# A change to a kernel

A Trainium2 kernel in Tile. Each change is traced through the code before it is run; then its result is given, and at the end why.

## The inputs

From the reference program:

~~~python
D_MODEL = 1024
BATCH = 1
SEQ = 512
DEPTH = 2
DEC_BATCH = 8
DEC_SEQ = 4
PAST_LEN = 4096
PAGE_SIZE = 128
N_AB = (DEPTH + 1) // 2
N_SSD = DEPTH // 2
ML_HEADS = 4
ML_DK = D_MODEL // 16
ML_DV = D_MODEL // 8
ML_QK = ML_HEADS * ML_DK
ML_V = ML_HEADS * ML_DV
GLA_HEADS = 4
GLA_DK = D_MODEL // 16
GLA_DV = D_MODEL // 8
GLA_QK = GLA_HEADS * GLA_DK
GLA_V = GLA_HEADS * GLA_DV
GLA_RANK = 16
GLA_TAU = 16.0
MIX_WIDTH = ML_V + GLA_V
AB_SPLITS = (ML_QK, ML_QK, ML_V, ML_V, ML_HEADS, ML_HEADS,
             GLA_QK, GLA_QK, GLA_V, GLA_V, GLA_RANK)
AB_IN = 2 * ML_QK + 2 * ML_V + 2 * ML_HEADS + 2 * GLA_QK + 2 * GLA_V + GLA_RANK
SSD_INNER = 2 * D_MODEL
SSD_HEADDIM = 64
SSD_HEADS = SSD_INNER // SSD_HEADDIM
SSD_STATE = 128
SSD_GROUPS = 4
SSD_HPG = SSD_HEADS // SSD_GROUPS
SSD_CONV = 4
SSD_CONV_DIM = SSD_INNER + 2 * SSD_GROUPS * SSD_STATE
SSD_IN = SSD_INNER + SSD_CONV_DIM + SSD_HEADS
D_FF = 4 * D_MODEL
CHUNK = 64
DN_ALPHA = (2 * DEPTH) ** 0.25
~~~

The reference program's inputs, by name, type and shape:

~~~text
x_prompt: float32 [1, 512, 1024]
x_sample: float32 [8, 4, 1024]
state_mlstm_C: float32 [1, 8, 4, 64, 128]
state_mlstm_n: float32 [1, 8, 4, 64]
state_mlstm_m: float32 [1, 8, 4]
state_gla_S: float32 [1, 8, 4, 64, 128]
state_ssd_h: float32 [1, 8, 32, 64, 128]
state_ssd_conv: float32 [1, 8, 3, 3072]
ab_w_in: float32 [1, 1024, 3096]
ab_ig_bias: float32 [1, 4]
ab_fg_bias: float32 [1, 4]
ab_ml_norm: float32 [1, 512]
ab_gla_wa2: float32 [1, 16, 256]
ab_gla_ba: float32 [1, 256]
ab_gla_norm: float32 [1, 512]
ab_w_out: float32 [1, 1024, 1024]
ssd_w_in: float32 [1, 1024, 5152]
ssd_conv_w: float32 [1, 4, 3072]
ssd_conv_b: float32 [1, 3072]
ssd_dt_bias: float32 [1, 32]
ssd_a_log: float32 [1, 32]
ssd_d: float32 [1, 32]
ssd_norm: float32 [1, 2048]
ssd_w_out: float32 [1, 2048, 1024]
mlp_w1: float32 [2, 1024, 4096]
mlp_w2: float32 [2, 4096, 1024]
ln_mix_g: float32 [2, 1024]
ln_mix_b: float32 [2, 1024]
ln_mlp_g: float32 [2, 1024]
ln_mlp_b: float32 [2, 1024]
~~~

## The kernel

This version passes the check below. Parts that the changes do not touch are left out, as marked.

~~~python
from contextlib import ExitStack, nullcontext
import numpy as np
import concourse.bass as bass
import concourse.tile as tile
from concourse import mybir
from concourse._compat import with_exitstack
F32 = mybir.dt.float32
F32R = mybir.dt.float32r
U32 = mybir.dt.uint32
AF = mybir.ActivationFunctionType
ALU = mybir.AluOpType
AX = mybir.AxisListType
PSUM = bass.MemoryType.PSUM
P = 128
D = 1024
KT = 8
NP = 512
NB, LS = 8, 4
NS = NB * LS
T = NP + NS
TH = T // 2
PB = NP - TH
HALVES = ((0, TH), (TH, T))
ALPHA = 4.0 ** 0.25
EPS = 1e-5
BIG = 1e38
# ... lines 27 to 32 stand in the diff
    i = np.arange(P)
    c["ident"] = np.eye(P)
# ... lines 35 to 49 left out
    c["smask"] = (s // LS == t // LS) & (s <= t)
# ... lines 51 to 53 left out
    c["seqm"] = (i % 32)[:, None] // LS == np.arange(NB)[None]
    r = np.ones(T); r[NP::LS] = 0
    c["rmask"] = np.broadcast_to(r, (P, T))
# ... lines 57 to 60 left out
    off, cols = {}, []
# ... lines 62 to 69 left out
def _sconsts():
# ... lines 71 to 75 left out
    off, cols, n = {}, [], 0
# ... lines 77 to 82 left out
class WeightStream:
    def __init__(self, tc, raw, hl, bufs):
        self.tc, self.nc, self.raw, self.hl, self.bufs = tc, tc.nc, raw, hl, bufs
        self.blocks, self.tiles, self.done, self.used = [], [], 0, 0
# ... lines 87 to 102 left out
            w = self.raw.tile([P, kt, P], F32, tag="wraw", name="wraw")
            nc.sync.dma_start(out=w, in_=src)
            hi = pool.tile([P, kt, P], F32R, tag="whi", name="whi")
# ... lines 106 to 112 left out
    def next(self):
        look = self.bufs + (self.extra_bufs if self.extra_phase is not None else 0)
        while self.done < len(self.blocks) and len(self.tiles) < self.used + look:
            self._emit()
        t = self.tiles[self.used]
        self.tiles[self.used] = None
        self.used += 1
        return t
@with_exitstack
def trunk_kernel(ctx, tc, a, stages=("ab", "mlp0", "ssd", "mlp1")):
    nc = tc.nc
    V, S, G, TE = nc.vector, nc.scalar, nc.gpsimd, nc.tensor
    cst = ctx.enter_context(tc.tile_pool(name="cst", bufs=1))
    raw = ctx.enter_context(tc.tile_pool(name="raw", bufs=3))
    hl = ctx.enter_context(tc.tile_pool(name="hl", bufs=HLB))
    psd = ctx.enter_context(tc.tile_pool(name="psd", bufs=3, space=PSUM))
    psm = ctx.enter_context(tc.tile_pool(name="psm", bufs=5, space=PSUM))
    def pm(name):
        return psm.tile([P, 512], F32, tag="m", name=name)
# ... lines 132 to 153 left out
    xh = [cst.tile([P, KT, TH], F32R, name=f"xh{h}") for h in range(2)]
    xl = [cst.tile([P, KT, TH], F32R, name=f"xl{h}") for h in range(2)]
    ones = cst.tile([P, P], F32, name="ones")
    V.memset(ones, 1.0)
# ... lines 158 to 160 left out
    def split(hi, lo, src):
        S.copy(hi, src)
        V.tensor_tensor(lo, src, hi.bitcast(F32), ALU.subtract)
    def take_x(pool, bufs=12):
        for h in range(2):
            ws.ahead(h + 1)
            with tc.high_priority():
                for k in range(0, KT, 2):
                    t = pool.tile([P, 2, TH], F32, tag="ft", name="xin", bufs=bufs)
                    nc.sync.dma_start(out=t, in_=a["xT"][h, :, k:k + 2])
                    split(xh[h][:, k:k + 2], xl[h][:, k:k + 2], t)
        ws.ahead(3)
        nc.sync.dma_start(out=lnp, in_=a["lnp"])
    def new_xf(pool, src):
        for h in range(2):
# ... lines 176 to 192 stand in the diff
            ps = pm("psd") if wide[0] and turn[0] % 2 else psd.tile([P, 512], F32, tag="d", name="psd")
        n = kt * 3
        i = 0
        hi, lo = w
# ... lines 197 to 207 stand in the diff
            with tc.high_priority():
                evac(hf, ps[:, :TH])
    def xrhs(k, hf):
        return xh[hf][:, k, :], xl[hf][:, k, :]
    def phase(ntile, rhs, kt, evac, head=0, tail=0, after=None):
        def group(ms):
            wt = [ws.next() for _ in ms]
            for hf in range(2):
                for m, w in zip(ms, wt):
                    dense(w, rhs, kt, hf, lambda h, p, m=m: evac(m, h, p))
                if after is not None and ms[-1] == ntile - 1:
                    after(hf)
        if head:
            group(list(range(head)))
        for m in range(head, ntile - tail):
            group([m])
        if tail:
            group(list(range(ntile - tail, ntile)))
    def residual(first, ln=None):
        def ev(m, hf, ps):
            x = xf[hf][:, m]
            if first:
                V.scalar_tensor_tensor(x, x, ALPHA, ps, ALU.mult, ALU.add)
            else:
                V.tensor_tensor(x, x, ps, ALU.add)
            if ln is not None:
                if m == 1:
                    sums[hf] = ln.tile([P, TH], F32, tag="lns", name="lns", bufs=2)
                    G.tensor_tensor(sums[hf], xf[hf][:, 0], x, ALU.add)
                elif 1 < m < KT - 1:
                    G.tensor_tensor(sums[hf], sums[hf], x, ALU.add)
        return ev
    sums = [None, None]
    def layernorm(hf, i, pool, out=None):
# ... lines 242 to 261 left out
        S.activation(rs, rs, AF.Exp, scale=-0.5)
        for k in range(KT):
            xk, gk, bk = x[:, k], g[:, k:k + 1], b[:, k:k + 1]
# ... lines 265 to 275 left out
    def mlp(l, pool, xp, out):
        for c in range(4):
            hid = {}
            def ev1(m, hf, ps):
# ... lines 280 to 282 left out
                c0, c1 = HALVES[hf]
# ... lines 284 to 287 left out
            def hrhs(k, hf):
                c0, c1 = HALVES[hf]
# ... lines 290 to 296 left out
    def ab(pool):
# ... lines 298 to 309 left out
        selt = pool.tile([P, 4, P], F32, tag="sc", name="selt", bufs=4)
        nc.sync.dma_start(out=selt, in_=a["sel"])
        S.copy(selr, selt)
# ... lines 313 to 319 left out
        n0 = pool.tile([P, 2, NB], F32, name="n0", bufs=1)
        nc.sync.dma_start(out=n0, in_=a["n0"])
# ... lines 322 to 325 left out
        def sc(name, shape=(P, NP)):
            return pool.tile(list(shape), F32, tag="sc", name=name, bufs=4)
        def small(name, shape, tag=None, bufs=1):
            return pool.tile(list(shape), F32, tag=tag or name, name=name, bufs=bufs)
        def rows_bc(r):
            S.copy(rb[0:4], r)
            V.tensor_tensor(rb[32:36], r, rb[0:4].bitcast(F32), ALU.subtract)
        def row_bc(h):
            p = pm("rowbc")
            for j in range(2):
# ... lines 336 to 341 stand in the diff
        def tokmajor(key, h):
            x = fm[key + "v", h]
            if h == 0:
# ... lines 345 to 368 stand in the diff
            x = fm[key][:, c0:c1]
            n1 = min(c1, NP)
            if kind in ("gq", "mk"):
                S.mul(x, ps, 0.125)
            elif kind in ("mo", "gg"):
                S.activation(x, ps, AF.Abs)
                S.activation(x, x, AF.Exp, scale=-1.0)
                S.activation(x, x, AF.Ln, bias=1.0)
                V.scalar_tensor_tensor(x, ps, 0.0, x, ALU.min, ALU.subtract)
# ... lines 378 to 393 stand in the diff
            st = small("bst", [P, 4, 6], bufs=2)
            mv = small("bmv", [P, 4, 2], bufs=2)
            for i in range(4):
                for j in range(i + 1):
                    TE.matmul(num[i], sT[:, i] if j == i else sT[:, (4, 7, 9)[j] + i - j - 1], vt[key][:, j, h, :w],
                              start=j == 0, stop=j == i)
                V.bn_stats(st[:, i], num[i][:, :128])
                V.bn_aggr(mv[:, i], st[:, i])
            mean, var = mv[:, :, 0], mv[:, :, 1]
            f = small("hf", [P, 4], bufs=2)
            nb = small("hb", [P, 4], bufs=2)
            if enm is None:
                S.activation(f, var, AF.Ln, bias=epsc)
                S.activation(f, f, AF.Exp, scale=-0.5)
            else:
                r = small("hr", [P, 4], bufs=2)
                for k in range(2):
                    d = pp[k][:, :260].rearrange("p (i c) -> p i c", i=2)[:, :, 128]
                    V.tensor_tensor(r[:, 2 * k:2 * k + 2], d, enm[:, 2 * k:2 * k + 2], ALU.max)
                    V.scalar_tensor_tensor(r[:, 2 * k:2 * k + 2], d, -1.0, r[:, 2 * k:2 * k + 2], ALU.mult, ALU.max)
                V.reciprocal(r, r)
                V.tensor_tensor(f, r, r, ALU.mult)
                V.tensor_tensor(f, f, var, ALU.mult)
                S.activation(f, f, AF.Ln, bias=epsc)
                S.activation(f, f, AF.Exp, scale=-0.5)
                V.tensor_tensor(f, f, r, ALU.mult)
            V.scalar_tensor_tensor(nb, mean, -1.0, f, ALU.mult, ALU.mult)
# ... lines 421 to 437 stand in the diff
            for q in range(2):
                p = pm("fst")
                for b in range(4):
                    TE.matmul(p[:, :260], kdt[q][:, b], vt[key][:, b, 2 * q:2 * q + 2].rearrange("p e c -> p (e c)"),
                              start=b == 0, stop=b == 3)
                st = pool.tile([P, 130], F32, tag="pst", name="pst", bufs=2)
                for e in range(2):
                    r = slice(64 * e, 64 * e + 64)
                    S.copy(st[r], p[r, 130 * e:130 * e + 130])
                nc.sync.dma_start(out=outs[:, q], in_=st[:, :128])
                if key == "m":
                    nc.sync.dma_start(out=a["p_n"][:, q:q + 1], in_=st[:, 128:129])
        def sample(key, q_, ksT, kstk, w, wl0, cols, den):
            st_in, st_out = a["C0" if key == "m" else "S0"], a["s_C" if key == "m" else "s_S"]
            vs = vraw[key]
            pbd = small("pbd", [P, 4, NS])
            V.tensor_tensor(pbd, ksT[:, None, :].broadcast_to([P, 4, NS]), hmask[:, :, None].broadcast_to([P, 4, NS]), ALU.mult)
            qz = small("qz", [P, 2, 2, NS])
            for q in range(2):
                qw = small("qw", [P, NS])
# ... lines 458 to 473 stand in the diff
                    nb = b1 - b0
# ... lines 475 to 480 stand in the diff
                    V.tensor_tensor(c0[q][:, b0:b1], c0[q][:, b0:b1], uv[:, :, :128], ALU.add)
                    if key == "m":
                        V.tensor_copy(nn[:, b0:b1], uv[:, :, 128])
                if key == "m":
                    nw = small("nw", [P, NB])
                    V.tensor_tensor(nw, n0[:, q], wl0[:, q], ALU.mult)
# ... lines 487 to 514 stand in the diff
                S.activation(f, f, AF.Ln, bias=epsc, scale=1.0 / 128)
                S.activation(f, f, AF.Exp, scale=-0.5)
                V.tensor_tensor(f, f, r, ALU.mult)
            else:
                S.activation(f, var[:, :P], AF.Ln, bias=epsc, scale=1.0 / 128)
                S.activation(f, f, AF.Exp, scale=-0.5)
# ... lines 521 to 527 stand in the diff
            for q in range(2):
                A = ft("A")
                t = ft("lat")
                for hf in range(2):
                    c0, c1 = HALVES[hf]
                    p = pm("la")
                    TE.matmul(p[:, :TH], wa2[:, q * P:(q + 1) * P], gate[:, c0:c1], start=True, stop=True)
                    S.activation(t[:, c0:c1], p[:, :TH], AF.Abs, bias=ba[:, q:q + 1])
                    V.tensor_scalar(A[:, c0:c1], p[:, :TH], ba[:, q:q + 1], 0.0, ALU.add, ALU.min)
                S.activation(t, t, AF.Exp, scale=-1.0)
                S.activation(t, t, AF.Ln, bias=1.0)
# ... lines 539 to 544 stand in the diff
            sst = small("sst", [P, NS], bufs=1)
            gla["sst"] = sst
            A, Q, K = gla["A"], [fm["gq", i] for i in range(2)], [fm["gk", i] for i in range(2)]
            zk = []
            for j in range(2):
                z = pool.tile([P, NP], F32, name=f"zk{j}", bufs=1)
                G.memset(z, 0.0)
                zk.append(z)
            skz = [pool.tile([P, 2, 4, NS], F32, name=f"skz{j}", bufs=1) for j in range(2)]
            for j in range(2):
                G.memset(skz[j], 0.0)
            n = 0
            for q in range(2):
                sT = gla["sT"][q] = pool.tile([P, 2, 10, P], F32, tag="sT", name="sT", bufs=2)
# ... lines 559 to 564 stand in the diff
                        TE.matmul(p[:, b * P:(b + 1) * P], K[q][:, b * P:(b + 1) * P], qm[:, e, b * P:(b + 1) * P],
                                  start=True, stop=True)
                    V.tensor_tensor(sT[:, e, 0:4], p.rearrange("p (b c) -> p b c", b=4),
                                    ident[:, None, :].broadcast_to([P, 4, P]), ALU.mult)
                for L in LEVELS[::-1] + (128, 256):
# ... lines 570 to 573 left out
                    F = sc("F")
                    Fv = F.rearrange("p (n u l) -> p n u l", u=2, l=L)
                    V.tensor_tensor(F.rearrange("p (n c) -> p n c", n=nb), A[q][:, :NP].rearrange("p (n c) -> p n c", n=nb),
                                    Av[:, :, 0, L - 1:L].broadcast_to([P, nb, 2 * L]), ALU.subtract)
# ... lines 578 to 581 left out
                    for e in range(2):
                        V.tensor_tensor(zq[:, :, e].rearrange("p b (n l) -> p b n l", l=L),
                                        Fv[:, :, 1].rearrange("p (b n) l -> p b n l", b=256 // m),
# ... lines 585 to 590 stand in the diff
                            TE.matmul(p[:, 2 * m * b:2 * m * (b + 1)], z[:, 2 * m * b:2 * m * b + P],
                                      zq[:, b].rearrange("p e t -> p (e t)"), start=True, stop=True)
                        pv = p.rearrange("p (b e t) -> p e b t", e=2, t=m)
                        if L < 64:
                            mask = C(f"lv{L}", "p (n l) -> p n l", l=L)[:, None].broadcast_to([P, 4, nb // 4, L])
                            for e in range(2):
                                V.copy_predicated(sT[:, e, 0:4].rearrange("p b (n u l) -> p b n u l", u=2, l=L)[:, :, :, 1],
                                                  mask.bitcast(U32), pv[:, e].rearrange("p b (n l) -> p b n l", l=L))
                        elif L == 64:
                            S.copy(sT[0:64, :, 0:4, 64:], pv[0:64])
                        else:
                            S.copy(sT[:, :, 4:10:5], pv)
                    else:
                        for i in range(2):
                            p = pm("gs")
                            TE.matmul(p, z[:, i * P:(i + 1) * P], zq[:, 0].rearrange("p e t -> p (e t)"), start=True, stop=True)
                            S.copy(sT[:, :, 5 + 2 * i:7 + 2 * i], p.rearrange("p (e b t) -> p e b t", e=2, b=2))
# ... lines 608 to 613 stand in the diff
                kt = pool.tile([P, 4, P], F32, tag="kdt", name="kdt", bufs=2)
                S.copy(kt, p.rearrange("p (b c) -> p b c", b=4))
                gla["kst"].append(kt)
            for L, mk in ((0, "seye"), (1, "sl1"), (2, "sl2")):
                z = skz[L % 2]
                zq = small("szq", [P, 2, NS])
                for q in range(2):
                    As, Qs, Ks = A[q][:, NP:], Q[q][:, NP:], K[q][:, NP:]
                    if L:
                        F = small("sF", [P, NS])
                        Fv = F.rearrange("p (n u l) -> p n u l", u=2, l=L)
                        Asv = As.rearrange("p (n u l) -> p n u l", u=2, l=L)
                        V.tensor_tensor(F.rearrange("p (n c) -> p n c", c=2 * L), As.rearrange("p (n c) -> p n c", c=2 * L),
                                        Asv[:, :, 0, L - 1:L].broadcast_to([P, NS // (2 * L), 2 * L]), ALU.subtract)
# ... lines 628 to 632 left out
                    else:
# ... lines 634 to 639 stand in the diff
                if L:
                    V.copy_predicated(sst, C(mk).bitcast(U32), p[:, :NS])
                else:
                    V.tensor_tensor(sst, p[:, :NS], C(mk), ALU.mult)
        def gla_last(q):
# ... lines 645 to 653 stand in the diff
            kz = small("gkz", [P, 2, 4, NS], bufs=1)
            G.memset(kz, 0.0)
            kstk = small("gkstk", [P, 2, P], bufs=1)
            for q in range(2):
                As = A[q][:, NP:].rearrange("p (b t) -> p b t", t=LS)
                last = As[:, :, LS - 1:LS]
                S.activation(w[:, q], A[q][:, NP:], AF.Exp, scale=1.0 / 16)
                S.activation(wl0[:, q, :, None], last, AF.Exp, scale=1.0 / 16)
                d = small("gdl", [P, NB, LS])
                V.tensor_tensor(d, last.broadcast_to([P, NB, LS]), As, ALU.subtract)
                d = d.rearrange("p b t -> p (b t)")
# ... lines 665 to 674 stand in the diff
            z, t, b = rw[0:4], rw[32:36], rw[64:68]
            V.tensor_copy(z, gate[32:36])
            S.activation(t, z, AF.Abs)
# ... lines 678 to 680 left out
            V.tensor_tensor_scan(out=b, data0=C("rmask")[32:36], data1=t, initial=0.0, op0=ALU.mult, op1=ALU.add)
            uw = pool.tile([P, T], F32, name="uw", bufs=1)
            G.memset(uw, 0.0)
            u = uw[0:4]
            V.tensor_tensor(u, gate[0:4], b, ALU.subtract)
            u1 = z
            V.tensor_copy(u1, u)
            V.tensor_tensor(u1[:, NP::LS], u[:, NP::LS], m0, ALU.max)
            M = t
            V.tensor_scalar(M, C("rmask")[0:4], 1.0, BIG, ALU.subtract, ALU.mult)
            V.tensor_tensor_scan(out=M, data0=M, data1=u1, initial=0.0, op0=ALU.add, op1=ALU.max)
            m = b
            V.tensor_tensor(m, b, M, ALU.add)
            nc.sync.dma_start(out=a["p_m"], in_=m[:, NP - 1:NP])
            ms = small("ms", [4, NB])
            V.tensor_copy(ms, m[:, NP + LS - 1::LS])
            nc.sync.dma_start(out=a["s_m"], in_=ms)
            enm = uw[64:68]
            S.activation(enm, m, AF.Exp, scale=-1.0)
            ml["enm"] = enm
            wl = uw[32:36]
            V.tensor_scalar(wl[:, :NP], u[:, :NP], M[:, NP - 1:NP], None, ALU.subtract)
            Ms = M[:, NP:].rearrange("p (b t) -> p b t", t=LS)
            V.tensor_tensor(wl[:, NP:].rearrange("p (b t) -> p b t", t=LS), u[:, NP:].rearrange("p (b t) -> p b t", t=LS),
                            Ms[:, :, LS - 1:LS].broadcast_to([4, NB, LS]), ALU.subtract)
            S.activation(wl, wl, AF.Exp)
            nM = uw[96:100]
            V.tensor_scalar(nM, M, -1.0, None, ALU.mult)
            nMs = small("nMs", [4, NS])
            wi = small("wi", [4, NB, LS])
            V.tensor_tensor(wi, m0[:, :, None].broadcast_to([4, NB, LS]), Ms, ALU.subtract)
            S.activation(wi, wi, AF.Exp)
            wl0 = pool.tile([4, NB], F32, name="wl0", bufs=1)
# ... lines 714 to 719 stand in the diff
            cols = pool.tile([P, 4, 68], F32, name="cols", bufs=1)
            V.tensor_copy(cols, p.rearrange("p (b c) -> p b c", b=4)[:, :, :68])
            ml["cols"] = cols
            bd = sc("bd")[0:4, :384].rearrange("p (j h t) -> p j h t", j=3, h=4)
            wls = small("wls", [4, NS])
            V.tensor_copy(wls, wl[:, NP:])
            for j, r in enumerate((u[:, NP:], wls, enm[:, NP:])):
                V.tensor_tensor(bd[:, j], r[:, None, :].broadcast_to([4, 4, NS]), i4[0:4, :, None].broadcast_to([4, 4, NS]), ALU.mult)
            p = pm("sc")
            for j in range(2):
                TE.matmul(p[:, 2 * j:2 * j + 2], bd[:, j].rearrange("p h t -> p (h t)"), ones[0:4, 0:2], start=True, stop=True)
            TE.matmul(p[:, 32:64], hstk[0:4], nMs, start=True, stop=True)
            TE.matmul(p[:, 128:256], ones[0:4], bd[:, 2].rearrange("p h t -> p (h t)"), start=True, stop=True)
            for q in range(2):
                TE.matmul(p[:, 64 + 32 * q:96 + 32 * q], hfeat[0:4, q], wi.rearrange("p b t -> p (b t)"), start=True, stop=True)
                TE.matmul(p[:, 4 + 8 * q:12 + 8 * q], hfeat[0:4, q], wl0, start=True, stop=True)
            sv = pool.tile([P, 256], F32, name="sv", bufs=1)
# ... lines 737 to 743 stand in the diff
            if e == 0:
                ml["E"] = pool.tile([P, 2, 10, P], F32, tag="sT", name="E", bufs=2)
            E = ml["E"][:, e]
            for i in range(4):
                u = cols[:, i, h:h + 1]
                V.tensor_scalar(E[:, i], bc[:, i * P:(i + 1) * P], u, 0.0, ALU.add, ALU.min)
                if i < 3:
                    o = (4, 7, 9)[i]
                    S.activation(E[:, o:o + 3 - i].rearrange("p b c -> p (b c)"), bc[:, (i + 1) * P:], AF.Exp, bias=u)
            S.activation(E[:, 0:4], E[:, 0:4], AF.Exp)
            G.affine_select(out=E[:, 0:4], in_=E[:, 0:4], pattern=[[0, 4], [1, P]], compare_op=ALU.is_ge, fill=0.0,
                            base=0, channel_multiplier=-1)
# ... lines 756 to 761 stand in the diff
            V.tensor_tensor(E[:, 0:4], E[:, 0:4], p.rearrange("p (b c) -> p b c", b=4), ALU.mult)
            p = pm("mo1")
            TE.matmul(p[:, :384], kz[:, :P], Q[:, P:NP], start=True, stop=True)
            V.tensor_tensor(E[:, 4:7], E[:, 4:7], p[:, :384].rearrange("p (b c) -> p b c", b=3), ALU.mult)
            p = pm("mo2")
# ... lines 767 to 778 stand in the diff
                kt = pool.tile([P, 4, P], F32, tag="kdt", name="kdt", bufs=2)
# ... lines 780 to 791 stand in the diff
                    V.tensor_scalar(kz[:, q, 2 * q + e], K[q][:, NP:], hm[:, e:e + 1], None, ALU.mult)
                TE.matmul(p[:, :NS], kz[:, q].rearrange("p h t -> p (h t)"), Q[q][:, NP:], start=q == 0, stop=q == 1)
            E = small("sE", [P, NS])
            V.tensor_scalar(E, sv[:, 32:64], sv[:, 0:1], 0.0, ALU.add, ALU.min)
            S.activation(E, E, AF.Exp)
# ... lines 797 to 808 stand in the diff
                dense(w, xrhs, KT, hf, lambda h, p, m=m: evac(m, h, p))
        for m, key in enumerate(order[:-4]):
            if m >= HEAD:
# ... lines 812 to 832 stand in the diff
        con = pool.tile([P, SCONSTS.shape[1]], F32, name="scon", bufs=1)
# ... lines 834 to 840 left out
        for i in range(2):
            t = pool.tile([P, 8, P], F32, name=f"xz{i}", bufs=1)
            G.memset(t, 0.0)
            xz.append(t)
        return con, prm, cv0, xz
    def ssd(pool, ypool, dram, right, ahead, consts):
        conv = ExitStack()
        cpool = conv.enter_context(tc.tile_pool(name="conv", bufs=1, side="right", reuse_waits="tile"))
# ... lines 849 to 860 left out
        rows = pool.tile([P, T], F32, tag="E", name="rows", bufs=2)
        cols = pool.tile([P, 5, 96], F32, name="scols", bufs=1)
        dec = pool.tile([P, 32, 12], F32, name="dec", bufs=1)
# ... lines 864 to 870 left out
                t = pool.tile([P, 4, TQ], F32, tag="fm", name="dtq", bufs=4)
# ... lines 872 to 898 left out
            rm = pool.tile([32, T], F32, tag="fm", name="rm", bufs=4)
# ... lines 900 to 953 left out
        def group(g, Bf, Cf):
# ... lines 955 to 966 left out
            for b in range(5):
                n = P if b < 4 else NS
                tk = slice(b * P, b * P + n)
                E = pool.tile([P, 8, P], F32, tag="E", name="E", bufs=2)
                E = E[:n, :, :n]
# ... lines 972 to 1050 left out
        def ev_z(g, j):
            def ev(hf, ps):
                c0, c1 = HALVES[hf]
# ... lines 1054 to 1096 left out
            Bf = pool.tile([P, T], F32, tag="fm", name="Bf", bufs=4)
            Cf = pool.tile([P, T], F32, tag="fm", name="Cf", bufs=4)
# ... lines 1099 to 1122 left out
        hpool = right.enter_context(tc.tile_pool(name="ssdh", bufs=1, side="right", reuse_waits="tile"))
# ... lines 1124 to 1141 left out
    def ssd_out(Y, yh, sqs, parts, norms, pool, xp, ypool):
# ... lines 1143 to 1145 left out
        yh.append(pool.tile([P, 4, T], F32R, name="yh1", bufs=1))
        parts(1, yh[1], None)
        lows.append(ypool.tile([P, 4, T], F32R, tag="Y", name="yl1", bufs=4))
        parts(1, yh[1], lows[1])
        def add(g):
            res = residual(g == 0)
            def ev(m, hf, ps):
                t = pool.tile([P, TH], F32, tag="ot", name="ot", bufs=2)
                V.tensor_tensor(t, ps, sqs[g, hf], ALU.mult)
                res(m, hf, t)
            return ev
# ... lines 1157 to 1159 left out
        for ms in ([0, 1, 2, 3], [4], [5], [6], [7]):
            wt = [ws.next() for _ in ms]
            for hf in range(2):
                for m, w in zip(ms, wt):
                    for g in range(2):
                        dense(w, rhs, 4, hf, lambda h, p: add(g)(m, h, p), 4 * g)
            if ms[0] == 0:
                norms((2, 3))
                for g in (2, 3):
                    for hf in range(2):
                        for j in range(4):
                            y = Y[g][:, j, slice(*HALVES[hf])]
                            G.tensor_tensor(y, y, sqs[g, hf], ALU.mult)
                    parts(g, lambda j, hf: xh[hf][:, 4 * g - 8 + j], lambda j, hf: xl[hf][:, 4 * g - 8 + j])
        phase(8, xrhs, KT, residual(False, xp), tail=TAIL, after=lambda hf: launch(layernorm(hf, 2, xp)))
# ... lines 1175 to 1177 left out
    while n < len(stages):
        st = stages[n]
        src = spill
        with ExitStack() as stk:
            if st == "ssd":
                right = stk.enter_context(ExitStack())
                ypool = right.enter_context(tc.tile_pool(name="ssdy", bufs=1, side="right", reuse_waits="tile"))
                dram = right.enter_context(tc.tile_pool(name="ssdd", bufs=1, space=bass.MemoryType.DRAM))
                if n == 0:
                    consts = ssd_consts(left.enter_context(tc.tile_pool(name="ssdc", bufs=1, reuse_waits="tile")))
                with tc.tile_pool(name="ssd", bufs=1, reuse_waits="tile") as pool:
                    if n == 0:
                        with tc.tile_pool(name="xin", bufs=1) as p2:
                            take_x(p2, 2)
# ... lines 1192 to 1198 stand in the diff
            xp = stk.enter_context(tc.tile_pool(name=f"x{n}", bufs=1, side="right" if st == "ab" else "left", reuse_waits="tile"))
            new_xf(xp, src)
            order = stk.enter_context(ExitStack())
            order.enter_context(tc.manual_schedule(engines={mybir.EngineType.PE}))
            wide[0] = False
            if st == "ab":
                with tc.tile_pool(name="hlxa", bufs=HLX, reuse_waits="tile") as hlx:
                    ws.lend(hlx, "abo", HLX)
                    phase(8, xrhs, KT, residual(True, xp), tail=TAIL, after=lambda hf: launch(layernorm(hf, 0, xp)))
                n += 1
            elif st == "ssd":
                with tc.tile_pool(name="ssdo", bufs=1, reuse_waits="tile") as pool, \
                        tc.tile_pool(name="hlxs", bufs=2, reuse_waits="tile") as hlx:
# ... lines 1212 to 1215 left out
            if n < len(stages) and stages[n].startswith("mlp"):
                with tc.tile_pool(name=stages[n], bufs=1, reuse_waits="tile") as pool, \
                        tc.tile_pool(name="hlxm" + stages[n], bufs=HLX, reuse_waits="tile") as hlx:
                    ws.lend(hlx, stages[n], HLX)
                    mlp(int(stages[n][3]), pool, xp, a["yT"] if n + 1 == len(stages) else None)
                    if n + 1 < len(stages):
                        ws.lend(None, None, 0)
                        ahead = [(ws.next(), psd.tile([P, 512], F32, tag="d", name="psd") if m < 3 else pm("psd"))
# ... lines 1224 to 1226 left out
                    flush()
# ... lines 1228 to 1244 left out
def layout(i):
# ... lines 1246 to 1253 left out
    sp = dict(mq=(0, 256), mk=(256, 512), mv=(512, 1024), mo=(1024, 1536), mi=(1536, 1540), mf=(1540, 1544),
              gq=(1544, 1800), gk=(1800, 2056), gv=(2056, 2568), gg=(2568, 3080), ga=(3080, 3096))
# ... lines 1256 to 1303 left out
    return dict(y_prompt=y[:NP].reshape(1, NP, D), y_sample=y[NP:].reshape(NB, LS, D),
                p_C=r["p_C"].transpose(1, 0, 2).reshape(1, 1, 4, 64, P), p_n=r["p_n"].T.reshape(1, 1, 4, 64),
                p_m=r["p_m"].reshape(1, 1, 4), p_S=r["p_S"].transpose(1, 0, 2).reshape(1, 1, 4, 64, P),
                s_C=st(r["s_C"]), s_n=r["s_n"].transpose(2, 1, 0).reshape(1, NB, 4, 64),
                s_m=r["s_m"].T.reshape(1, NB, 4), s_S=st(r["s_S"]),
                p_h=r["p_h"].transpose(0, 2, 1).reshape(1, 1, 32, 64, P),
# ... lines 1310 to 1327 left out
~~~

## The check

Each version is built for the chip and then run in the instruction-level simulator with its race detector on. The run must end, and the outputs must be finite and agree with the reference within bounds. A version can fail by a data race, a semaphore race, a deadlock, NaN or inf, wrong values, a read of memory that it has not written, or a refusal by the build. The simulator fills memory that was never written with NaN and refuses most reads of bytes that still belong to an earlier tile. Tile gives a tile its slot at its first write; tiles of one tag take their slots in the order in which the code first writes them, while other ready work may be reordered; a deadlock over slots is found when the kernel is built.

## Change 1, to the kernel above

~~~diff
--- before.py
+++ after.py
@@ -27,6 +27,7 @@
 HLB, HLX = 5, 4
 HEAD, TAIL = 5, 5
 LNW = 8, 24, 50
+W = dict(dec=12, gates=60, sc=12, lev=16, v=8, kd=8, out=20, end=12, c0=20, u=10, s=12, ml=14)
 LEVELS = (64, 32, 16, 8, 4, 2, 1)
 def _consts():
     c = {}
@@ -176,17 +177,25 @@
             xf[h] = pool.tile([P, KT, TH], F32, name=f"xf{h}", bufs=1)
             if src is not None:
                 S.dma_start(out=xf[h], in_=src[h])
-    tasks, last = [], [None]
+    lanes, last = {}, [None]
     turn, wide = [0], [False]
-    def launch(gen):
-        tasks.append([next(gen), gen])
-    def advance():
-        tasks[0][0] = next(tasks[0][1], None)
-        if tasks[0][0] is None:
-            tasks.pop(0)
+    def launch(gen, lane="norm"):
+        lanes.setdefault(lane, []).append([next(gen), gen])
+    def advance(q):
+        q[0][0] = next(q[0][1], None)
+        if q[0][0] is None:
+            q.pop(0)
+    def tick():
+        for q in lanes.values():
+            if q and q[0][0] > 0:
+                q[0][0] -= 1
+            elif q:
+                advance(q)
     def flush():
-        while tasks:
-            advance()
+        while any(lanes.values()):
+            for q in lanes.values():
+                if q:
+                    advance(q)
     def dense(w, rhs, kt, hf, evac, k0=0, ps=None):
         if ps is None:
             turn[0] += 1
@@ -197,11 +206,7 @@
         for k in range(k0, k0 + kt):
             rh, rl = rhs(k, hf)
             for wt, rt in ((hi, rh), (hi, rl), (lo, rh)):
-                if tasks:
-                    if tasks[0][0] == 0:
-                        advance()
-                    else:
-                        tasks[0][0] -= 1
+                tick()
                 last[0] = TE.matmul(ps[:, :TH], wt[:, k, :], rt, start=i == 0, stop=i == n - 1).ins
                 i += 1
         if evac is not None:
@@ -336,6 +341,10 @@
                 TE.matmul(p[:, 256 * j:256 * j + 256], selr[:, h], rb[:, 256 * j:256 * j + 256], start=True, stop=True)
             return p
         gate = ft("gate")
+        ready = set()
+        def need(*keys):
+            while not ready.issuperset(keys):
+                yield 0
         fm = {}
         vt = {}
         vraw = {}
@@ -345,24 +354,29 @@
                 vt[key] = pool.tile([P, 4, 4, 130], F32, tag="vt", name="vt", bufs=2)
                 G.memset(vt[key][:, :, :, 128:], 1.0)
                 vraw[key] = pool.tile([P, 4, NS], F32, tag="vs", name="vs", bufs=1)
+            yield W["v"]
             p = pm("vtr")
             for b in range(4):
                 TE.transpose(p[:, b * P:(b + 1) * P], x[:, b * P:(b + 1) * P], ident)
             S.copy(vt[key][:, :, h, :128], p.rearrange("p (b c) -> p b c", b=4))
             G.tensor_copy(vraw[key][:, h], x[:, NP:])
             if h == 3:
+                yield W["v"]
                 p = pm("vstk")
                 TE.transpose(p[:, :P], vraw[key].rearrange("p h t -> p (h t)"), ident)
                 st = pool.tile([P, 130], F32, tag="vstk", name="vstk", bufs=2)
                 V.memset(st[:, 128:], 1.0)
                 S.copy(st[:, :128], p[:, :P])
                 vraw[key] = st
+                ready.add(key + "vt")
         def evac(m, hf, ps):
             key = order[m]
             c0, c1 = HALVES[hf]
             kind, i = key
             if kind == "gate":
                 S.activation(gate[:, c0:c1], ps, AF.Identity, bias=gbias)
+                if hf == 1:
+                    ready.add(key)
                 return
             if hf == 0:
                 fm[key] = ft(kind)
@@ -378,16 +392,13 @@
                 S.activation(x, x, AF.Exp)
                 if kind == "gg":
                     V.tensor_tensor(x, x, ps, ALU.mult)
-                mx = gla if kind == "gg" else ml
-                cg = mx["cg"][i]
-                G.tensor_tensor(cg[:, c0:n1], cg[:, c0:n1], x[:, :n1 - c0], ALU.mult)
-                if hf == 1:
-                    V.tensor_tensor(mx["y"][:, i], mx["y"][:, i], x[:, PB:], ALU.mult)
             else:
                 S.copy(x, ps)
+            if hf == 1:
+                ready.add(key)
         order = [("gate", 0)] + [(k, i) for k, n in (("gq", 2), ("gk", 2), ("gv", 4), ("mq", 2), ("mk", 2),
                                                      ("mv", 4), ("gg", 4), ("mo", 4)) for i in range(n)]
-        def head_out(key, h, sT, enm=None):
+        def head_out(mx, key, h, sT, enm=None):
             pp = [pm("num"), pm("num")]
             w = 128 if enm is None else 130
             num = [pp[i // 2][:, 130 * (i % 2):130 * (i % 2) + w] for i in range(4)]
@@ -421,17 +432,23 @@
             hn = sc("hn")
             for i in range(4):
                 S.activation(hn[:, i * P:(i + 1) * P], num[i][:, :128], AF.Identity, scale=f[:, i:i + 1], bias=nb[:, i:i + 1])
+            yield
             p = pm("hot")
             for i in range(4):
                 TE.transpose(p[:, i * P:(i + 1) * P], hn[:, i * P:(i + 1) * P], ident)
             cg = ft("cg", NP)
             V.tensor_scalar(cg, p, gn[key][:, h:h + 1], None, ALU.mult)
-            return cg
+            mx["cg"].append(cg)
+            yield
         def finish(mx, kk, hf):
             c0, c1 = HALVES[hf]
             n = min(c1, NP) - c0
             for h in range(4):
-                split(xh[hf][:, kk + h, :n], xl[hf][:, kk + h, :n], mx["cg"][h][:, c0:c0 + n])
+                cg, x = mx["cg"][h][:, c0:c0 + n], fm["gg" if mx is gla else "mo", h][:, c0:c1]
+                G.tensor_tensor(cg, cg, x[:, :n], ALU.mult)
+                split(xh[hf][:, kk + h, :n], xl[hf][:, kk + h, :n], cg)
+                if hf == 1:
+                    V.tensor_tensor(mx["y"][:, h], mx["y"][:, h], x[:, PB:], ALU.mult)
             if hf == 1:
                 split(xh[1][:, kk:kk + 4, PB:], xl[1][:, kk:kk + 4, PB:], mx["y"])
         def final_state(kdt, key, outs):
@@ -458,16 +475,35 @@
                 V.tensor_tensor(qw, q_[q][:, NP:], w[:, q], ALU.mult)
                 for e in range(2):
                     V.tensor_scalar(qz[:, q, e], qw, hm[:, e:e + 1], None, ALU.mult)
+            c0 = []
+            for q in range(2):
+                t = pool.tile([P, NB, 128], F32, tag="z4", name="c0", bufs=2)
+                S.dma_start(out=t, in_=st_in[:, q])
+                c0.append(t)
+            yield W["c0"]
             num = pm("snum")
             nv = num[:, :P].rearrange("p (h t) -> p h t", h=4)
             TE.matmul(num[:, :P], vs[:, :128], pbd.rearrange("p h t -> p (h t)"), start=True, stop=False)
-            c0 = [None, None]
             for q in range(2):
-                c0[q] = pool.tile([P, NB, 128], F32, tag="z4", name="c0", bufs=2)
-                S.dma_start(out=c0[q], in_=st_in[:, q])
                 for b in range(NB):
                     TE.matmul(nv[:, 2 * q:2 * q + 2, LS * b:LS * b + LS], c0[q][:, b], qz[:, q, :, LS * b:LS * b + LS],
                               start=False, stop=q == 1 and b == NB - 1)
+            y = small("sy", [P, P], bufs=2)
+            S.copy(y, num[:, :P])
+            d = None
+            if key == "m":
+                d = pm("sden")
+                TE.matmul(d[:, :P], ones, pbd.rearrange("p h t -> p (h t)"), start=True, stop=False)
+                for q in range(2):
+                    qn = small("qn", [P, 2, NB, LS])
+                    V.tensor_tensor(qn, qz[:, q].rearrange("p e (b t) -> p e b t", b=NB),
+                                    n0[:, q, None, :, None].broadcast_to([P, 2, NB, LS]), ALU.mult)
+                    TE.matmul(d[:, 64 * q:64 * q + 64], ones, qn.rearrange("p e b t -> p (e b t)"), start=False, stop=q == 1)
+                r = small("sr", [P, P])
+                S.activation(r, d[:, :P], AF.Abs)
+                V.tensor_tensor(r, r, den[:, :P], ALU.max)
+                V.reciprocal(r, r)
+            for q in range(2):
                 G.tensor_tensor(c0[q], c0[q], wl0[:, q, :, None].broadcast_to([P, NB, 128]), ALU.mult)
                 nn = small("nn", [P, NB])
                 for b0, b1 in ((0, 3), (3, 6), (6, 8)):
@@ -475,6 +511,7 @@
                     vm = sc("vm", [P, nb, 130])
                     G.tensor_tensor(vm, vs[:, None, :].broadcast_to([P, nb, 130]),
                                     seqm[:, b0:b1, None].broadcast_to([P, nb, 130]), ALU.mult)
+                    yield W["u"]
                     u = pm("supd")
                     TE.matmul(u[:, :130 * nb], kstk[:, q], vm.rearrange("p b c -> p (b c)"), start=True, stop=True)
                     uv = u[:, :130 * nb].rearrange("p (b c) -> p b c", b=nb)
@@ -487,28 +524,17 @@
                     V.tensor_tensor(nn, nn, nw, ALU.add)
                     nc.sync.dma_start(out=a["s_n"][:, q], in_=nn)
                 nc.sync.dma_start(out=st_out[:, q], in_=c0[q])
-            y = small("sy", [P, P])
-            S.copy(y, num[:, :P])
+            yield W["s"]
             mu = pm("smu")
             TE.matmul(mu[:, :P], ones, y, start=True, stop=True)
             V.scalar_tensor_tensor(y, mu[:, :P], -1.0 / 128, y, ALU.mult, ALU.add)
             sq = small("ssq", [P, P])
             S.activation(sq, y, AF.Square)
+            yield W["s"]
             var = pm("svar")
             TE.matmul(var[:, :P], ones, sq, start=True, stop=True)
             f = small("sf", [P, P])
             if key == "m":
-                d = pm("sden")
-                TE.matmul(d[:, :P], ones, pbd.rearrange("p h t -> p (h t)"), start=True, stop=False)
-                for q in range(2):
-                    qn = small("qn", [P, 2, NB, LS])
-                    V.tensor_tensor(qn, qz[:, q].rearrange("p e (b t) -> p e b t", b=NB),
-                                    n0[:, q, None, :, None].broadcast_to([P, 2, NB, LS]), ALU.mult)
-                    TE.matmul(d[:, 64 * q:64 * q + 64], ones, qn.rearrange("p e b t -> p (e b t)"), start=False, stop=q == 1)
-                r = small("sr", [P, P])
-                S.activation(r, d[:, :P], AF.Abs)
-                V.tensor_tensor(r, r, den[:, :P], ALU.max)
-                V.reciprocal(r, r)
                 r2 = small("sr2", [P, P])
                 V.tensor_tensor(r2, r, r, ALU.mult)
                 V.tensor_tensor(f, r2, var[:, :P], ALU.mult)
@@ -521,7 +547,7 @@
             V.tensor_tensor(y, y, f, ALU.mult)
             y4 = y.rearrange("p (h t) -> p h t", h=4)
             V.tensor_tensor(y4, y4, gn[key][:, :, None].broadcast_to([P, 4, NS]), ALU.mult)
-            return y4
+            (gla if key == "g" else ml)["y"] = y4
         gla = {}
         def gla_decay():
             gla["A"] = []
@@ -539,6 +565,7 @@
                 V.tensor_tensor(t, A, t, ALU.subtract)
                 V.tensor_tensor_scan(out=A, data0=C("rmask"), data1=t, initial=0.0, op0=ALU.mult, op1=ALU.add)
                 gla["A"].append(A)
+                yield W["dec"]
         def gla_scores():
             gla["sT"] = {}
             gla["kst"] = []
@@ -559,6 +586,7 @@
                 qm = pool.tile([P, 2, NP], F32, tag="z4", name="qm", bufs=2)
                 for e in range(2):
                     S.activation(qm[:, e], Q[q][:, :NP], AF.Identity, scale=hm[:, e:e + 1])
+                yield W["sc"]
                 for e in range(2):
                     p = pm("gd")
                     for b in range(4):
@@ -585,6 +613,7 @@
                                         qm[:, e].rearrange("p (b n u l) -> p b n u l", b=256 // m, u=2, l=L)[:, :, :, 1], ALU.mult)
                     V.tensor_tensor(z.rearrange("p (n u l) -> p n u l", u=2, l=L)[:, :, 0],
                                     K[q][:, :NP].rearrange("p (n u l) -> p n u l", u=2, l=L)[:, :, 0], Fv[:, :, 0], ALU.mult)
+                    yield W["lev"]
                     if L <= 128:
                         p = pm("gs")
                         for b in range(256 // m):
@@ -608,6 +637,7 @@
                 kd = sc("kd")
                 S.activation(kd, A[q][:, :NP], AF.Exp, bias=gla_last(q), scale=-1.0 / 16)
                 V.tensor_tensor(kd, kd, K[q][:, :NP], ALU.mult)
+                yield W["kd"]
                 p = pm("kdt")
                 for b in range(4):
                     TE.transpose(p[:, b * P:(b + 1) * P], kd[:, b * P:(b + 1) * P], ident)
@@ -634,6 +664,7 @@
                         V.tensor_copy(zq[:, q], Qs)
                         for e in range(2):
                             V.tensor_scalar(z[:, q, 2 * q + e], Ks, hm[:, e:e + 1], None, ALU.mult)
+                yield W["kd"]
                 p = pm("ss")
                 for q in range(2):
                     TE.matmul(p[:, :NS], z[:, q].rearrange("p h t -> p (h t)"), zq[:, q], start=q == 0, stop=q == 1)
@@ -645,9 +676,17 @@
             t = small("alast", [P, 1])
             V.tensor_scalar(t, gla["A"][q][:, NP - 1:NP], 1.0 / 16, None, ALU.mult)
             return t
-        def gla_out():
-            gla["cg"] = [head_out("g", h, gla["sT"][h // 2][:, h % 2]) for h in range(4)]
-            final_state(gla["kst"], "g", a["p_S"])
+        def pipeline(gens, gap):
+            todo, live = list(gens), []
+            while todo or live:
+                if todo:
+                    live.append(todo.pop(0))
+                for g in list(live):
+                    if next(g, "end") == "end":
+                        live.remove(g)
+                    else:
+                        yield gap
+        def gla_samples():
             A, K = gla["A"], [fm["gk", i] for i in range(2)]
             w = small("gw", [P, 2, NS], bufs=1)
             wl0 = small("gwl0", [P, 2, NB], bufs=1)
@@ -665,10 +704,11 @@
                 S.activation(d, d, AF.Exp, scale=1.0 / 16)
                 for e in range(2):
                     V.scalar_tensor_tensor(kz[:, q, 2 * q + e], K[q][:, NP:], hm[:, e:e + 1], d, ALU.mult, ALU.mult)
+                yield W["kd"]
                 p = pm("gkt")
                 TE.transpose(p[:, :P], kz[:, q].rearrange("p h t -> p (h t)"), ident)
                 S.copy(kstk[:, q], p[:, :P])
-            gla["y"] = sample("g", [fm["gq", i] for i in range(2)], gla["sst"], kstk, w, wl0, None, None)
+            yield from sample("g", [fm["gq", i] for i in range(2)], gla["sst"], kstk, w, wl0, None, None)
         ml = {}
         def ml_gates():
             rw = pool.tile([P, T], F32, name="rw", bufs=1)
@@ -714,6 +754,7 @@
             V.tensor_copy(wl0, wi[:, :, LS - 1])
             V.tensor_copy(nMs, nM[:, NP:])
             ml["nM"] = nM
+            yield W["gates"]
             p = pm("uwt")
             for b_ in range(4):
                 TE.transpose(p[:, b_ * P:(b_ + 1) * P], uw[:, b_ * P:(b_ + 1) * P], ident)
@@ -737,7 +778,7 @@
             V.tensor_copy(sv[:, :20], p[:, :20])
             V.tensor_copy(sv[:, 32:256], p[:, 32:256])
             ml["sv"] = sv
-        def ml_scores(h):
+        def ml_head(h):
             q, e = h // 2, h % 2
             cols = ml["cols"]
             bc = row_bc(h)
@@ -756,6 +797,7 @@
             K, Q = fm["mk", q], fm["mq", q]
             kz = sc("kz")
             S.activation(kz, K[:, :NP], AF.Identity, scale=hm[:, e:e + 1])
+            yield W["ml"]
             p = pm("md")
             for i in range(4):
                 TE.matmul(p[:, i * P:(i + 1) * P], kz[:, i * P:(i + 1) * P], Q[:, i * P:(i + 1) * P], start=True, stop=True)
@@ -767,12 +809,12 @@
             TE.matmul(p[:, :256], kz[:, P:2 * P], Q[:, 2 * P:NP], start=True, stop=True)
             TE.matmul(p[:, 256:384], kz[:, 2 * P:3 * P], Q[:, 3 * P:NP], start=True, stop=True)
             V.tensor_tensor(E[:, 7:10], E[:, 7:10], p[:, :384].rearrange("p (b c) -> p b c", b=3), ALU.mult)
-            return E
-        def ml_out():
-            rows_bc(ml["nM"][:, :NP])
-            ml["cg"] = [head_out("m", h, ml_scores(h), ml["cols"][:, :, 64 + h]) for h in range(4)]
+            yield W["ml"]
+            yield from head_out(ml, "m", h, E, ml["cols"][:, :, 64 + h])
+        def ml_last():
             kts = []
             for q in range(2):
+                yield W["kd"]
                 p = pm("mkt")
                 for b in range(4):
                     TE.transpose(p[:, b * P:(b + 1) * P], fm["mk", q][:, b * P:(b + 1) * P], ident)
@@ -780,12 +822,15 @@
                 V.tensor_tensor(kt.rearrange("p b (e c) -> p b e c", e=2), p.rearrange("p (b e c) -> p b e c", b=4, e=2),
                                 ml["cols"][:, :, 32 + 2 * q:34 + 2 * q, None].broadcast_to([P, 4, 2, 64]), ALU.mult)
                 kts.append(kt)
+            yield W["end"]
             final_state(kts, "m", a["p_C"])
+        def ml_samples():
             sv = ml["sv"]
             K, Q = [fm["mk", i] for i in range(2)], [fm["mq", i] for i in range(2)]
             kz = small("gkz", [P, 2, 4, NS], bufs=1)
             G.memset(kz, 0.0)
             kstk = small("gkstk", [P, 2, P], bufs=1)
+            yield W["kd"]
             p = pm("mss")
             for q in range(2):
                 for e in range(2):
@@ -797,12 +842,40 @@
             V.tensor_tensor(E, E, C("smask"), ALU.mult)
             V.tensor_tensor(E, E, p[:, :NS], ALU.mult)
             for q in range(2):
+                yield W["kd"]
                 p = pm("mkt2")
                 TE.transpose(p[:, :P], kz[:, q].rearrange("p h t -> p (h t)"), ident)
                 V.tensor_scalar(kstk[:, q], p[:, :P], sv[:, 2:3], None, ALU.mult)
             w = sv[:, 64:128].rearrange("p (q t) -> p q t", q=2)
             wl0 = sv[:, 4:20].rearrange("p (q b) -> p q b", q=2)
-            ml["y"] = sample("m", Q, E, kstk, w, wl0, None, sv[:, 128:256])
+            yield from sample("m", Q, E, kstk, w, wl0, None, sv[:, 128:256])
+        def gla_lane():
+            gla["cg"] = []
+            yield from need(("gate", 0))
+            yield W["dec"]
+            yield from gla_decay()
+            yield from need(("gq", 1), ("gk", 1))
+            yield from gla_scores()
+            yield from need("gvt")
+            yield from pipeline([head_out(gla, "g", h, gla["sT"][h // 2][:, h % 2]) for h in range(4)], W["out"])
+            yield W["end"]
+            final_state(gla["kst"], "g", a["p_S"])
+            ready.add("gla")
+            yield from gla_samples()
+            yield from need("ml")
+            yield from ml_samples()
+        def ml_lane():
+            ml["cg"] = []
+            yield from need(("gate", 0))
+            yield from ml_gates()
+            yield from need("gla", ("mq", 1), ("mk", 1))
+            rows_bc(ml["nM"][:, :NP])
+            ready.add("mscores")
+            yield from pipeline([ml_head(h) for h in range(4)], W["ml"])
+            yield from ml_last()
+            ready.add("ml")
+        launch(gla_lane(), "gla")
+        launch(ml_lane(), "ml")
         heads = [ws.next() for _ in range(HEAD)]
         for hf in range(2):
             for m, w in enumerate(heads):
@@ -812,21 +885,14 @@
                 w = ws.next()
                 for hf in range(2):
                     dense(w, xrhs, KT, hf, lambda h, p, m=m: evac(m, h, p))
-            if key == ("gate", 0):
-                gla_decay()
-                ml_gates()
-            elif key[0] in ("gv", "mv"):
-                tokmajor(key[0][0], key[1])
-            if key == ("gk", 1):
-                gla_scores()
-            elif key == ("gv", 3):
-                gla_out()
-            elif key == ("mv", 3):
-                ml_out()
+            if key[0] in ("gv", "mv"):
+                launch(tokmajor(key[0][0], key[1]), "v")
         tails = [ws.next() for _ in range(4)]
         for hf in range(2):
             for m, w in enumerate(tails, len(order) - 4):
                 dense(w, xrhs, KT, hf, lambda h, p, m=m: evac(m, h, p))
+            if hf == 0:
+                flush()
             finish(gla, 4, hf)
             finish(ml, 0, hf)
     def ssd_consts(pool):
@@ -1192,7 +1258,8 @@
                     out = ssd(pool, ypool, dram, right, ahead, consts)
                 left.close()
             if st == "ab":
-                with tc.tile_pool(name="ab", bufs=1, reuse_waits="tile") as pool:
+                with tc.tile_pool(name="ab", bufs=1, reuse_waits="tile") as pool, \
+                        tc.manual_schedule(engines={mybir.EngineType.PE}):
                     ab(pool)
                 if "ssd" in stages:
                     consts = ssd_consts(left.enter_context(tc.tile_pool(name="ssdc", bufs=1, reuse_waits="tile")))
~~~

### Trace

1. Hunks in order.
   - `W` is a table of gaps.
   - `tasks` becomes `lanes`, with `tick`, `advance(q)` and a `flush` over all lanes. `dense` calls `tick()` before every matmul.
   - `ready`/`need` are added. `tokmajor` becomes a generator filling `vt`, `vraw`. `evac` marks keys ready and no longer multiplies gg/mo into `cg`.
   - `head_out` becomes a generator appending `cg`. `finish` now does the gate multiplies, reading `fm["gg"/"mo", h]`.
   - `sample` moves its c0 loads, the `d`/`r` block and `y` (`sy`, 2 buffers).
   - `gla_decay`, `gla_scores`, `ml_gates`, `ml_head`, `ml_last` and the samples gain yields; `pipeline` is added.
   - Two lanes are launched before the head group. A flush stands after the tails' first half.
   - The ab pool runs with PE in manual order.

2. Python mechanics. `launch` runs `next(gen)` after `setdefault`. No generator body printed calls `launch`, so `lanes` does not change size inside `tick`. `advance` pops on None; every yield gives an integer, 0 included. `need("gvt")` tests the string itself, and `ready.add(key + "vt")` adds "gvt". In `flush`, a lane polling "ml" yields 0 while the ml lane advances in the same pass, so it ends. This closes.

3. Tick arithmetic. One dense with kt=8 is 24 ticks; a yield of W costs W+1. The head group runs five blocks at hf 0, then five at hf 1. Gate is ready after dense 6, tick 144; gk1 after dense 10, tick 240. Later block m completes at 48(m+1): gv3 at 432, mk1 at 624, mv0 at 672, mv3 at 816. The tails' first half ends at 46·24 = 1104.

4. GLA lane. Tick 145 passes the gate need; decay parts run at 158 and 171. Scores start at 241. Per q: 13 + 9·17 + 9 = 175, twice gives 591; three sample levels give 618. "gvt" came shortly after 432. The four-head pipeline yields 1+2+2+2+1 = 8 times at 21 ticks: 786. The end gap gives 799, where "gla" is set.

5. Question: does `ml_lane` read `vt["m"]` too early, since it never calls `need("mvt")`? It starts at 799; mk1 is ready. h0's third step, the first `head_out`, comes at 844 (799, 814, 829, 844). `tokmajor` for mv3 launches at 816, transposes at 825 and stacks at 834. All `vt["m"]` writes are traced before 844, and `vraw["m"]` is the stacked tile before ml_samples. The missing need does not bite with these constants.

6. PSUM across yields. `num` is drained into `hn` before the yield; `bc` is read before ml_head's first yield; `snum` is copied into `y` and `sden` into `r` with no yield between. `d` and `num` come from separate `pm` tiles, so one start flag does not clear the other's bits; the Trainium skill's PSUM page puts that clearing at one bank. This closes.

7. Tag "sc", 4 slots. After the ml pipeline's third round, `hn0` and `kz2` are live; with one `vm` from the gla lane that is three. Each is released by a transpose or matmul later in PE order without needing a fifth slot. Tag "sT": E for q=0 replaces a gla tile whose heads ended by 786. "z4": c0 follows qm, whose last reads lie in the scores. "sy" has two buffers and both results are held until `finish`: two tiles, two slots.

8. Sample operands. `r` moves earlier with its `pbd`, `qz`, `den` and `n0` inputs, all written above it. GpSimd takes only SBUF operands in `finish` (`cg`, gate tile), which is legal. `finish` at hf 1 reads `x[:, PB:]`: 272−240 = 32 columns, matching y. No fault.

9. Lifetimes of the gate tiles. Before, `evac` ended gg's use at once: `G.tensor_tensor(cg[:, c0:n1], cg[:, c0:n1], x[:, :n1 - c0], ALU.mult)`. So only one or two gg tiles were live at a time beside the eight cg. Now `finish` reads `fm["gg" if mx is gla else "mo", h]`, at hf 0 and again at hf 1. All four gg tiles are therefore held from their evacuation to the very end.

10. Count at the tails. `fm[key] = ft(kind)` gives gg 4 and mo 4; `cg = ft("cg", NP)` gives 4 for gla and 4 for ml. All sixteen are written before `finish(…, 1)` and read by it. How many slots does `ft` have? Its definition is left out. `take_x(pool, bufs=12)` allocates tag "ft" as `[P, 2, TH]`, which is 544 floats, exactly one `[P, T]` tile; the other printed call, for ssd, passes 2, so the default 12 fits ab's own pool. Other shared tags repeat one count (`selt` and `sc` both 4). The old flow also peaks at 12: four gla cg + mq 2 + mk 2 + four ml cg, then eight cg + mo 4.

11. With 12 slots, walk the end. Eight cg and gg0..3 fill the ring. mo0 at hf 0 is the thirteenth live tile and needs a release. The only remaining releases are the reads in `finish(…, 1)`. Those follow `split(xh[hf]…)` of hf 0 and the evacuation of the tails at hf 1. The hf 1 evacuation writes the same mo tile, which has no slot. For ml, `finish` also reads mo itself. Can reordering break the ring? A gg tile is released only by its hf 1 multiply. For gla that needs `cg`, `gg` and, for y, the sample: no mo directly. But `split` at hf 1 writes `xh[1][:, 4+h]`, which must follow the matmuls of every tail at hf 1 that read that slice, as `xrhs` reads all eight k. The hf 0 split likewise follows the hf 0 tail matmuls.

12. A correction to the previous step: the gg multiply at hf 1 does not itself write xh, so gg could be released early if another engine's work were moved ahead; cg could not, since its split reads it. Does that suffice? At hf 0, `split` writes xh[0] after the four tails' hf 0 matmuls. The next multiply, on `cg[:, 272:]`, touches columns disjoint from hf 0's split. So gg release could in principle precede the mo writes, freeing four slots, if the scheduler hoists GpSimd and VectorE work past traced mo writes. PE order adds no wait to those reads. Yet the earlier middle is tight too: at tick 696, gq 2, gk 2, A 2, mq 2, mk 2 and two cg make 12 when mv1 wants a thirteenth, whose release also lies in work traced around 799 to 817. psd holds three tiles, and the fixed PE order stalls once pending evacuations fill them. Hoisting would have to rescue several such points.

13. Weighing. Logic, tick order, PSUM and the 4-slot ring close. The leading suspicion is the "ft" ring: sixteen tiles live at the tails and thirteen at tick 696, against a printed default of twelve, under a PE order now fixed. The slot count is inferred, since `ft` is left out, and hoisting could save some points. The missing "mvt" need is harmless by 10 ticks. The forecast is a slot deadlock found at build, ahead of a pass.

Verdict before the run: it deadlocks (chance of passing: 34 in 100).

### Result

The version passed the check.

## Why change 1 passed

A near version deadlocked:

~~~text
DeadlockException: Deadlock detected!
Tile whi_2515 (needed by I-2517, InstTensorCopy from kernel.py::108) is waiting for a slot of tag 'whi' (without tag= or offset=, a tile's tag is its name) of pool 'hl' (bufs=5); all of that tag's slots are held by whi_1909, whi_2110, whi_2264, whi_2379, whi_2509.
Tile wraw_3079 (needed by I-3080, InstDMACopy from kernel.py::105) is waiting for a slot of tag 'wraw' (without tag= or offset=, a tile's tag is its name) of pool 'raw' (bufs=3); all of that tag's slots are held by wraw_2513, wraw_2519, wraw_2525.
[cut]
~~~

From that version to this one:

~~~diff
--- before.py
+++ after.py
@@ -489,5 +489,5 @@
                     TE.matmul(nv[:, 2 * q:2 * q + 2, LS * b:LS * b + LS], c0[q][:, b], qz[:, q, :, LS * b:LS * b + LS],
                               start=False, stop=q == 1 and b == NB - 1)
-            y = small("sy", [P, P])
+            y = small("sy", [P, P], bufs=2)
             S.copy(y, num[:, :P])
             d = None
~~~

The place that decides is `sample`. The change moves `y = small("sy", [P, P])` ahead of the state updates and ends with `(gla if key == "g" else ml)["y"] = y4`, a view of that tile. `finish` reads both results only after the tails, so the two "sy" tiles are alive together. `y = small("sy", [P, P], bufs=2)` gives each a slot. The rule, from the description of Tile under the check and from the message, is that a tile takes its slot at its first write and waits while all of the tag's slots are held.

With the helper's default `bufs=1`, the second first write, `S.copy(y, num[:, :P])` for "m", needs the gla tile released. That tile is last read at `split(xh[1][:, kk:kk + 4, PB:], xl[1][:, kk:kk + 4, PB:], mx["y"])`, whose target `xh[1]` matmuls of every hf 1 tail read first. PE is in manual order, and the ml sample's later matmul on `y` is traced before those tail matmuls, so the wait closes a cycle.

The near version's printed message shows only weight tiles "whi" and "wraw" waiting for slots, as they would behind a stalled PE; its "sy" line is not among them and is likely in the cut part. The one differing line pins the cause.

On a chip. No chip run of this version is shown, and a pass in the simulator leaves that open.

The trace in hindsight. Steps 10 to 13 went wrong over the slots: they set "sixteen tiles live at the tails" against "a printed default of twelve" and gave hoisting too little weight. Twelve is printed only as the default of `take_x`, called with 2 in the ssd branch; nothing printed says that `ft` uses it. The slot count was assumed, and the pass shows that the ring holds.

Step 10's old peak of twelve stands on the printed lines: old `evac` took all four mo tiles at hf 0 and wrote each again at hf 1, beside eight cg. But a peak of live tiles does not give the number of slots. Step 12's count at tick 696 is right too; only that the thirteenth tile lacks a slot rests on the guess. Step 11 undercounts: mq and mk are also live when mo0 is written at tick 1032, since `ml_samples` reads them only after the ml pipeline's sixteen gaps end at 1039.

Step 4 stands: its pipeline yields eight times, and 241 plus two times 175 gives 591 because `LEVELS[::-1] + (128, 256)` has nine levels.

Step 7 did reach the decisive line, "two tiles, two slots", yet closed it in a clause, without asking what one slot would do under fixed PE order. Step 13's margin of 10 ticks runs from the stacking at 834; the last write of `vt["m"]` is at 825, so by the gaps in `W` the margin to 844 is 19, and the run fits it. Step 2's "every yield gives an integer" misses the two bare `yield` lines of `head_out`, which give None; they do no harm, because `pipeline` yields its own gap in their place.

To carry over. When a result tile is kept past its function and a second call fills the same tag before the first is read, compare the tag's printed `bufs` with the results alive together, above all where an engine's order is fixed. Do not borrow an unseen helper's slot count from a call on another pool or tag.
